# A change to a kernel

A Trainium2 kernel in raw Bass. Each change is traced through the code before it is run; then its result is given, and at the end why.

## The inputs

From the reference program:

~~~python
D_MODEL = 2048
BATCH = 1
SEQ = 256
DEPTH = 2
N_EVEN = (DEPTH + 1) // 2
N_ODD = DEPTH // 2
N_MEM = 256
ROPE_THETA = 500000.0
ROT_FRAC = 4
EPS = 1e-6
Q_BLOCK = 128
MLA_HEADS = 8
MLA_Q_RANK = 512
MLA_KV_RANK = 256
MLA_NOPE = 128
MLA_ROPE = 64
MLA_V = 128
MOBA_HEADS = 8
MOBA_DH = 128
MOBA_BLOCK = 256
MOBA_TOPK = 3
MOBA_QCHUNK = 32
SWA_HEADS = 16
SWA_KV_HEADS = 2
SWA_DH = 64
SWA_WINDOW = 128
DIL_HEADS = 6
DIL_DH = 128
DIL_PATTERNS = ((128, 1), (512, 4), (2048, 16))
MEM_HEADS = 4
MEM_DH = 128
MEMQ_W = MEM_HEADS * MEM_DH
EVEN_VW = MLA_HEADS * MLA_V + MOBA_HEADS * MOBA_DH + MEMQ_W
EVEN_SPLITS = (MLA_Q_RANK, MLA_KV_RANK, MLA_ROPE, 3 * MOBA_HEADS * MOBA_DH, MEMQ_W, EVEN_VW)
EVEN_IN = sum(EVEN_SPLITS)
ODD_VW = SWA_HEADS * SWA_DH + DIL_HEADS * DIL_DH + MEMQ_W
ODD_SPLITS = ((SWA_HEADS + 2 * SWA_KV_HEADS) * SWA_DH, 3 * DIL_HEADS * DIL_DH, MEMQ_W, ODD_VW)
ODD_IN = sum(ODD_SPLITS)
GRID_W = 64
CTX_LEN = 256
N_MIXERS = 2
N_LRU = (DEPTH + 1) // 2
def setup_inputs(seed=0):
    out = dict(first_inputs(seed))
    for name, value in second_inputs(seed + 1).items():
        if name != "x":
            out[name + "_2"] = value
    return out
def setup_inputs(seed=0):
    import zlib
    import numpy as np
    out = dict(_drawn_inputs(seed))
    spreads = {}
    factors = {'ev_norm_g': 8.0,
     'ev_q_norm_g': 8.0,
     'ev_kv_norm_g': 8.0,
     'ev_mem_norm_g': 8.0,
     'od_norm_g': 8.0,
     'od_sinks': 33.362,
     'od_mem_norm_g': 8.0,
     'final_norm_g': 2.807,
     'lru_conv_b_2': 3.117,
     'lru_gate_b_2': 25.695,
     'att_q_norm_2': 8.0,
     'att_k_norm_2': 8.0,
     'att_lambda_2': 6.981,
     'att_subln_2': 4.822}
    for name, (base, spread) in spreads.items():
        noise = np.random.default_rng([zlib.crc32(name.encode()), seed]).standard_normal(out[name].shape)
        drawn = base * np.exp(spread * noise) if base else spread * noise
        out[name] = __import__('jax').numpy.asarray(drawn.astype(out[name].dtype))
    for name, factor in factors.items():
        out[name] = (out[name] * factor).astype(out[name].dtype)
    return out
~~~

## The kernel

This version passes the check below. Parts that the changes do not touch are left out, as marked.

~~~python
import math
from contextlib import ExitStack
import numpy as np
import concourse.bass as bass
from concourse import mybir
F32 = mybir.dt.float32
F32R = mybir.dt.float32r
ACT = mybir.ActivationFunctionType
ALU = mybir.AluOpType
AX = mybir.AxisListType.X
P = 128
SEQ = 256
D = 2048
KT = D // P
# ... lines 15 to 47 left out
CHUNK = 512
SLOTS = 8
HIS = 4
UNIT = 2 * CHUNK
CONSTS = {}
MASKW = P + SEQ
def _lay_consts():
    at = 0
    for name, width in (("ident", P), ("axial", TT * 2 * 64), ("mla", TT * 4 * 32), ("r32", TT * 4 * 16),
                        ("r16", TT * 4 * 8), ("causal", MASKW), ("swa", MASKW), ("dil", MASKW)):
        CONSTS[name] = (at, width)
        at += width
    return at
NCONST = _lay_consts()
NCONST_ALL = CONSTS["mla"][0]
def shape_constants():
    out = np.zeros((P, NCONST), np.float32)
    def put(name, a):
        at, width = CONSTS[name]
        out[:, at:at + width] = a.reshape(P, width)
# ... lines 68 to 102 left out
for _t, _tile in enumerate(VECTORS):
    _row = 0
    for _name, _, _n in _tile:
        VEC_AT[_name] = VEC_COL[_t] + _row
# ... lines 107 to 156 left out
def lay_turns(first, plan, units):
    turns, at = [], 0
    for j, (heads, i, counts, pairs) in enumerate(plan):
        gaps = []
        for count, p in zip(counts, pairs):
            gaps.append(with_mod(units[at:at + count], p))
            at += count
        turns.append(Turn(first + j, heads, i, gaps))
    assert at == len(units)
# ... lines 166 to 216 left out
for _stage, _n in (("od_out", 36), ("lru_in", 64), ("lru_out", 40), ("att_in", 128), ("att_out", 32)):
    for _u in range(_n):
        _queue([(_stage, _u)])
        if _stage == "att_in" and _u >= 32 and _u % 32 in GATE_BEHIND:
            _queue([("gate_mod", _u // 32 * 8 - 8 + _u % 32 // 2)])
POS = {unit: at for at, unit in enumerate(RING)}
assert len(POS) == len(RING)
UNIT0 = {stage: POS[stage, 0] for stage in ("od_out", "lru_in", "lru_out", "att_in", "att_out")}
LO_BY = []
def shared_lo(name, u):
    return name == "lru_out" and u < 2 or u % 2 == 1 and (name == "lru_out" and u >= 32 or name == "att_in" and u < 16)
SPLIT_BEFORE = []
_made = [0, 0]
for _name, _u in RING:
    SPLIT_BEFORE.append(sum(_made))
# ... lines 232 to 242 stand in the diff
    n = ATT_SPLIT * ((i if isinstance(i, int) else 0) + 1) + u
    return POS["att_in", n] if n < ATT_SPLIT * GROUPS else POS["att_out", n - ATT_SPLIT * GROUPS]
def used_by(U):
    return 2 if U + 1 < len(RING) and RING[U + 1][0] == "gate_mod" else 1
ROWS_BEFORE = {4: (0, 1), 6: (2, 3), 7: (4, 5)}
def split_behind(U):
    return min(SPLIT_BEFORE[U + 1] + HIS, SPLIT_BEFORE[U + AHEAD + 1])
CHUNK_UNITS = {"uq": 2, "ukv": 1, "ev_out": 10, "od_out": 9}
def units_of(stage):
    return CHUNK_UNITS.get(stage, 8)
def multiplied(stage, c):
    return max(POS[stage, u] for u in range(c * units_of(stage), (c + 1) * units_of(stage))) + 1
def unit_width(stage, u):
    if stage == "ev_a" and u >= 8:
        return 2 * (EV_LAT - EV_CKV)
    return 2 * (OD_IN % CHUNK) if stage == "od_c" else UNIT
# ... lines 259 to 262 left out
for _g, _chunk in enumerate(EVICTED):
# ... lines 264 to 303 left out
YT = [("ev", p, 4 + j % 4) for j, p in enumerate((8, 9))] + [("ev", p, 2 + p % 2) for p in (4, 5, 6, 7)] + [("ev", p, 6 + p % 2) for p in range(4)] \
    + [("od", p, (0, 4, 5, 2, 4, 5, 2, 4, 5)[p]) for p in range(9)]
YT_AT = {(layer, p): j for j, (layer, p, _) in enumerate(YT)}
# ... lines 307 to 312 left out
def build(nc, t, consts, out):
    ctx = ExitStack()
    with ctx:
        def sb(name, shape, dtype=F32, owner=ctx):
            return owner.enter_context(nc.sbuf_tensor(name, shape, dtype))
        def sem(name):
            return ctx.enter_context(nc.semaphore(name))
        PS = ctx.enter_context(nc.psum_tensor("ps", [P, 8, CHUNK], F32))
        X = sb("x_res", [P, TT, D])
        CST = sb("consts", [P, NCONST_ALL])
        GT = sb("vectors_t", [P, VEC_COL[-1]])
        CS = sb("cond_t", [P, 2 * KT + 32])
        SEL = sb("row_sums", [P, 1])
        MODT = sb("mod_t", [P, 2, 48, 2])
        BC = sb("bcast", [P, 272])
        ST = sb("stats", [P, 9, 4])
        HS = sb("head_stats", [P, 2, 16])
        SC = sb("scalars", [P, 512])
        with ExitStack() as as_landed:
            RA = sb("ring", [P, SLOTS, UNIT], owner=as_landed)
        WL = sb("ring_lo", [P, SLOTS, UNIT], F32R)
        WH = sb("ring_hi", [P, HIS, UNIT], F32R)
        with ExitStack() as first:
            MKVB = sb("mem_kv", [P, 2 * TT * 2 * MEMW], owner=first)
            with ExitStack() as start:
                MEMB = sb("mem_rows", [P, TT * D], owner=start)
                M1H = sb("mem_hi", [P, KT * SEQ], F32R, owner=start)
                M1L = sb("mem_lo", [P, KT * SEQ], F32R, owner=start)
                GRB = sb("vector_rows", [P, 4 * P], owner=start)
            HB = sb("proj", [P, 12800], owner=first)
            ATH = sb("act_hi", [P, 22 * SEQ], F32R, owner=first)
# ... lines 344 to 352 stand in the diff
            return WH[:, SPLIT_BEFORE[U] % HIS, 0:n]
        def low(U, n=UNIT):
            return WL[:, U % SLOTS, 0:n]
        def const(name):
            at, width = CONSTS[name]
            if at < NCONST_ALL:
                return CST[:, at:at + width]
            return CSTA[:, at - NCONST_ALL:at - NCONST_ALL + width]
        def vec(name, k=0, n=1):
            return GT[:, VEC_AT[name] + k:VEC_AT[name] + k + n]
        def at(v, i=None, per=0):
            return v if i is None else i * per + v
# ... lines 365 to 379 left out
        JUNK_A = AR[:, 3072:3072 + D]
# ... lines 381 to 387 left out
        S = a_s.rearrange("p (a c) -> p a c", a=2)
# ... lines 389 to 392 left out
        XN, CN, CX = (BUF[:, j * TT * D:(j + 1) * TT * D].rearrange("p (t d) -> p t d", t=TT) for j in range(3))
        FG = BUF[:, 12288:12288 + D]
        TMP_B = BUF[:, 14336:16384].rearrange("p (j c) -> p j c", j=4)
        YL = BUF[:, 0:KT * 2 * SEQ].rearrange("p (k s) -> p k s", s=2 * SEQ)
        l_xc, l_gw, l_ri, SG, l_hs, LAF, LWF = carve(BUF, 8192, (1024, 1024, 2048, 512, 1024, 1024, 1024))
        XC = l_xc.rearrange("p (b c s) -> p b c s", b=2, c=2)
        GW = l_gw.rearrange("p (b j d) -> p b j d", b=2, j=4)
        RI = l_ri.rearrange("p (j s) -> p j s", j=4)
        HSC = l_hs.rearrange("p (d s) -> p d s", d=2)
        LTMP = l_hs
        LA = LAF.rearrange("p (d s) -> p d s", d=2)
        LW = LWF.rearrange("p (d s) -> p d s", d=2)
        LTAB = SC[:, 164:164 + 18 * 12].rearrange("p (k j) -> p k j", j=12)
        BV = SC[:, 380:404].rearrange("p (b j) -> p b j", b=2)
        NSINK = SC[:, 404:436].rearrange("p (h t) -> p h t", t=TT)
        NLAM = SC[:, 436:437]
        CZ = SC[:, 0:(KT + 1) * MOD_COLS - 2]
        SQX, SQL, SQC, SQG = (SC[:, j:j + 8].rearrange("p (t c) -> p t c", t=TT) for j in (72, 56, 64, 80))
        XG, JUNK_C = XN, BUF[:, 16384:16384 + CHUNK]
        MSC = SC[:, 440:504]
# ... lines 413 to 420 stand in the diff
        RV = d_v.rearrange("p (t c) -> p t c", t=4)
        RG = d_g.rearrange("p (t c) -> p t c", t=2)
        DYT = d_y.rearrange("p (k s) -> p k s", s=SEQ)
        DQK = d_qkt.rearrange("p (h c) -> p h c", h=4)
        DE = d_e.rearrange("p (a c s) -> p a c s", a=2, c=2)
        DPT = d_pt.rearrange("p (a c) -> p a c", a=2)
        OS = d_os.rearrange("p (t c) -> p t c", t=TT)
        GACC = d_y[:, 3 * 1024:3 * 1024 + CHUNK]
        DSQ = BUF[:, 13312:16384]
        DT1, DT2 = d_qkt[:, 0:512], d_qkt[:, 512:1024]
        DS48, DS8 = SC[:, 0:48], SC[:, 48:56]
        DYH, DYL = FTH[:, :, 0:SEQ], FTL[:, :, 0:SEQ]
        s_mem = [sem(f"mem_landed{q}") for q in range(4)]
        s_first_rows = sem("first_vector_rows_loaded")
        s_const, s_consta, s_rows, s_x, s_bc, s_ctx, s_fg, s_cx2, s_out = map(sem, (
            "const_loaded", "first_const_loaded", "vector_rows_loaded", "x_loaded", "bcast_loaded",
            "ctx_loaded", "final_g_loaded", "ctx_loaded_again", "out_stored"))
        s_w = [sem(f"weights_landed{j}") for j in range(SLOTS)]
        s_hi, s_lo, s_lop, s_wused = map(sem, ("weights_hi", "weights_lo_by_vector", "weights_lo_by_gpsimd", "weight_units_used"))
        s_vt, s_vec, s_cond, s_cs, s_cz = map(sem, ("vectors_transposed", "vectors_ready", "cond_hi", "cond_ready", "cond_spaced"))
        s_sq, s_sqc, s_ms, s_rt, s_rs = map(sem, ("squares_summed", "chunk_squares_summed", "mean_square", "root_taken", "rstd_ready"))
        s_xn, s_xt, s_tmp, s_xh, s_xl = map(sem, ("rows_normalized", "rows_transposed", "features_scaled", "features_hi", "features_lo"))
        s_gd, s_ge, s_rh, s_re = map(sem, ("chunk_first_tile_done", "chunk_evicted", "residual_gated", "residual_added"))
        s_rope, s_kpe, s_kpt = map(sem, ("rope_done", "kpe_transposed", "kpe_ready"))
        s_kd, s_kdt, s_kts, s_t1, s_qk, s_sc, s_sm, s_mx, s_ex, s_pt, s_pe, s_o, s_rl, s_ys, s_yt, s_yh, s_ye = map(sem, (
            "swa_keys_doubled", "swa_keys_transposed", "swa_keys_ready", "head_qk_transposed", "head_qk_ready", "head_scores",
            "head_masked", "head_max", "head_exp", "head_p_transposed", "head_p_ready", "head_out", "head_recip", "head_y",
            "y_pair_transposed", "y_pair_hi", "y_pair_lo"))
        s_sk, s_sk2, s_l2 = map(sem, ("sink_shifted", "sink_max", "sink_added"))
        s_mods, s_modt, s_modd, s_msc = map(sem, ("mod_rows_ready", "mod_summed", "mod_ready", "mod_scale_ready"))
        s_gm, s_gsum = map(sem, ("gate_mod_step", "gate_summed"))
        s_dve = sem("vector_step")
        s_lam, s_exl, s_ltab, s_xg, s_xn0, s_xn1 = map(sem, (
            "lru_decay_ready", "lru_exp_ready", "lru_table_ready", "x_times_final_g", "rows0_chunk_normalized", "rows1_chunk_normalized"))
# ... lines 455 to 460 stand in the diff
        s_yhi, s_ylo = map(sem, ("y_hi", "y_lo"))
        s_dg, s_gb, s_gbe = map(sem, ("gate_diag", "gate_bcast", "gate_bcast_ready"))
        s_dqe, s_dstep, s_tstep, s_pstep, s_dm, s_dp0, s_qn = map(sem, (
            "diff_chunk_evicted", "diff_head_step", "diff_tail_step", "diff_prep_step", "diff_qk_ms", "diff_qk_root", "diff_qk_normal"))
        s_e1, s_e2, s_e3, s_e4, s_e5, s_e8, s_e9, s_e10, s_e11, s_oe = map(sem, (
            "diff_qk_transposed", "diff_qk_ready", "diff_scores", "diff_max", "diff_exp", "diff_weights",
            "diff_w_transposed", "diff_w_ready", "diff_o", "diff_o_ready"))
        s_om, s_or, s_oy, s_dyt, s_dye = map(sem, ("diff_o_ms", "diff_o_root", "diff_y", "diff_y_transposed", "diff_y_ready"))
        s_osq = sem("diff_o_square")
        N_CONST_BC = 5
        S_ROWS = 16 * sum(len(tile) for tile in VECTORS[1:])
        OUT_AHEAD = 6
        OUT_UNITS = ([(c, u) for c in range(2) for u in range(OUT_AHEAD)] + [(c, u) for c in range(2) for u in range(OUT_AHEAD, 8)]
                     + [(c, u) for c in range(2, 4) for u in range(8)])
        OUT_DONE = [max(j for j, unit in enumerate(OUT_UNITS) if unit[0] == c) + 1 for c in range(4)]
        OUT_FILL = ((0, 1), (2,), (3,), (4,), (5,), (6,), (7,), (8, 9))
        block = ctx.enter_context(nc.Block())
        def landed(U, i=None, per=0):
            return at(16 * (U // SLOTS + 1), i, 16 * per // SLOTS)
        def lo_made(U, i=None, per=0, turns=0):
            pool, before = LO_BY[U]
            per = ATT_SPLIT if per == ATT_RING else per
            return s_lop if pool else s_lo, at(before + 1 - turns * per, i, per)
        def raw_free(U, i=None, per=0, turns=0):
            return s_wused, at(U + 1 - turns * per, i, per)
        @block.sync
        def _(sp):
# ... lines 488 to 496 left out
            def chunk_loop(stage, w, col0, count):
                for u in range(KT // 2):
                    unit(UNIT0[stage] + u, w, u * 2, 2, col0, CHUNK)
                with sp.Fori(1, count) as i:
                    for u in range(KT // 2):
                        unit(UNIT0[stage] + u, w, u * 2, 2, i * CHUNK + col0, CHUNK, i, KT // 2)
# ... lines 503 to 516 left out
            for U, (stage, u) in enumerate(RING[:FIRST_LOOPED]):
# ... lines 518 to 521 left out
                if U == 7:
                    for v, tile in enumerate(VECTORS[1:], 1):
# ... lines 524 to 544 left out
            def lru_units(i):
                loop = i is not None
                for b in range(2):
                    n = sp.snap(i * 2 + b) if loop else b
                    for part in range(2):
                        for half in range(2):
                            U = UNIT0["lru_in"] + b * 4 + part * 2 + half
                            unit(U, lw, half * 8, 8, i * 256 + (part * D + b * P) if loop else part * D + b * P, P, i, 8 if loop else 0)
# ... lines 553 to 556 left out
                    for d in range(2):
                        for g in range(2):
                            sp.dma_start(GW[:, b, d * 2 + g, :], gwv[:, d, g, bass.ds(n, 1), :]).then_inc(s_gw[b], 16)
# ... lines 560 to 563 left out
            for u in range(KT // 2):
                unit(UNIT0["lru_out"] + 32 + u, t["lru_w_out_2"][0], u * 2, 2, 3 * CHUNK, CHUNK)
            def att_units(i=None):
                for j in range(4):
                    for u in range(8):
                        n = j * 8 + u
                        unit(POS["att_in", n] if i is None else POS["att_in", ATT_SPLIT + n] - ATT_RING, t["att_w_in_2"][0], u * 2, 2,
                             j * D if i is None else i * CHUNK + j * D, CHUNK, i, ATT_RING)
                        if i is not None and n in GATE_BEHIND:
                            unit(POS["gate_mod", n // 2] - ATT_RING, t["mod_w_2"][1], n // 2 * 2, 2, i * CHUNK + (2 * D - CHUNK), CHUNK, i, ATT_RING)
# ... lines 574 to 576 left out
            for j, (c, u) in enumerate(OUT_UNITS[:16]):
                unit(UNIT0["att_out"] + j, t["att_w_out_2"][0], u * 2, 2, c * CHUNK, CHUNK)
            with sp.Fori(2, 4) as i:
                for u in range(8):
                    unit(UNIT0["att_out"] + u, t["att_w_out_2"][0], u * 2, 2, i * CHUNK, CHUNK, i, 8)
# ... lines 582 to 593 left out
        def _(pe):
            def split_ready(U, i=None, per=0):
                pe.wait_ge(*lo_made(U, i, per))
            def multiply(U, k0, nk, kt, n, tiles, x, i=None, per=0, hold=None, order=None, tile_done=None):
                split_ready(U, i, per)
                stage, g = RING[U - GATE_TAKEN] if U >= GATE_TAKEN else (None, 0)
                if stage == "gate_mod":
                    pe.wait_ge(s_gm, at(2 * g + 2, i, 16))
                k_first, k_last = order or (0, kt - 1)
                wh, wl = (w.rearrange("p (k n) -> p k n", k=nk) for w in (high(U, nk * n), low(U, nk * n)))
                for m, bank in tiles:
                    if hold is not None and m in hold:
                        pe.wait_ge(*hold[m])
                    for k in range(k0, k0 + nk):
                        xh, xl = x(k, m)
                        for j, (a, w) in enumerate(((xh, wh), (xh, wl), (xl, wh))):
# ... lines 610 to 613 left out
            def product(stage, c, kt, n, tiles, x, i=None, per=0):
                units = -(-kt // 2)
                for u in range(units):
                    multiply(UNIT0[stage] + c * units + u, 2 * u, min(2, kt - 2 * u), kt, n, tiles, x, i, per)
# ... lines 618 to 790 left out
            for u in range(8):
# ... lines 792 to 794 left out
                if u == 4:
                    pe.wait_ge(s_rows, S_ROWS)
                    for v, rows in enumerate(VEC_ROWS[1:], 1):
# ... lines 798 to 902 left out
            def lru_first(part, half, lat):
                U = UNIT0["lru_in"] + part * 2 + half
                split_ready(U)
# ... lines 906 to 912 left out
                for k in range(8):
# ... lines 914 to 916 left out
                    for j, (W, x) in enumerate(((high(U), FTH), (high(U), FTL), (low(U), FTH))):
                        mm = pe.matmul(PS[:, part * 2, tokens], W[:, k * P:(k + 1) * P], x[:, kk, tokens],
# ... lines 919 to 924 left out
                to_features(tiles_of(XN), 2 * c, 2)
            lru_first(0, 1, 0)
            lru_first(1, 1, 0)
            lru_first(0, 0, 0)
            lru_normal(0)
            lru_first(1, 0, 0)
            lru_normal(1)
            lru_normal(2)
            lru_first(0, 0, 1)
            lru_normal(3)
            lru_first(0, 1, 1)
            lru_first(1, 0, 1)
# ... lines 937 to 948 stand in the diff
                pe.wait_ge(s_xc, n(1))
                for part in range(2):
                    if part:
# ... lines 952 to 958 stand in the diff
                            for j, (W, x) in enumerate(((high(U), FTH), (high(U), FTL), (low(U), FTH))):
                                mm = pe.matmul(PS[:, part * 2 + b, :], W[:, w], x[:, kk, :],
                                               start=(kk == 0 and j == 0), stop=(kk == KT - 1 and j == 2))
                        mm.then_inc(s_wused, 1)
            features_ready()
            lru_gates(0)
            lru_products(1)
            lru_gates(1)
            with pe.Fori(1, KT // 2) as i:
                for b in range(2):
                    lru_products(b, i)
                    lru_gates(b, i)
            def gate_row(j, bank, held):
# ... lines 972 to 974 left out
                for k in range(4):
                    mm = pe.matmul(PS[:, bank, k * P:(k + 1) * P], ONES, DIAG(j)[:, k, :], start=True, stop=True)
# ... lines 977 to 984 left out
            for u in range(8):
# ... lines 986 to 989 left out
                multiply(UNIT0["lru_out"] + u, 2 * u, 2, KT, CHUNK, all_tiles(0), lru_y,
# ... lines 991 to 993 left out
            for u in range(8):
                multiply(UNIT0["lru_out"] + 8 + u, 2 * u, 2, KT, CHUNK, all_tiles(1), ft,
# ... lines 996 to 1004 left out
            for u in range(8):
                multiply(UNIT0["lru_out"] + 32 + u, 2 * u, 2, KT, CHUNK, [(0, 0), (1, 1)], ft)
# ... lines 1007 to 1129 left out
            def out_unit(j):
# ... lines 1131 to 1133 left out
                multiply(UNIT0["att_out"] + j, 2 * u, 2, KT, CHUNK, [(m, 2 * ((c + 1) % 2) + m) for m in range(TT)], att_y,
                         tile_done=s_gd if j == len(OUT_UNITS) - 1 else None)
            last = GROUPS - 1
            for s in range(8):
# ... lines 1138 to 1141 left out
                for n, j in enumerate(OUT_FILL[s]):
# ... lines 1143 to 1171 left out
        def _(act):
# ... lines 1173 to 1176 left out
            def hi(U, n=UNIT, i=None, per=0):
                act.wait_ge(s_w[U % SLOTS], landed(U, i, per))
                if SPLIT_BEFORE[U] >= HIS:
                    act.wait_ge(s_wused, at(SPLIT_UNITS[SPLIT_BEFORE[U] - HIS] + 1, i, per))
                act.copy(high(U, n), raw(U, n)).then_inc(s_hi, 1)
            def his(stage, units, n=UNIT, i=None, per=0):
                for u in units:
                    hi(UNIT0[stage] + u if i is not None else POS[stage, u], n, i, per)
# ... lines 1185 to 1194 left out
            def squares(r, rows, junk):
                for j, row in enumerate(rows):
# ... lines 1197 to 1250 left out
            def y_hi_of(layer, p):
                j = YT_AT[layer, p]
                act.wait_ge(s_yt, j + 1)
                act.copy(ATH[:, 2 * p * SEQ:(2 * p + 2) * SEQ], PS[:, YT[j][2], :]).then_inc(s_yh, 1)
            def head_turn(turn):
                h, n0 = turn.heads, 2 * turn.number
                for a in range(1 if h.pair else 2):
                    act.wait_ge(s_t1, n0 + a + (2 if h.pair else 1))
                    w = SEQ if h.pair else 2 * SEQ
                    ins = act.copy(QKT[:, a, 0:w], PS[:, 4 + a, 0:w])
                    if h is MLA:
                        ins = act.copy(QRT[0:ROPE, a, 0:SEQ], PS[0:ROPE, 6 + a, 0:SEQ])
# ... lines 1263 to 1338 left out
            for j, (first, end) in enumerate(((0, MLA_QR), (0, MLA_QR), (EV_CKV, EV_KPE), (EV_CKV, EV_KPE))):
# ... lines 1340 to 1376 left out
            act.copy(a_kt, PS[:, 5, :]).then_inc(s_kts, 1)
# ... lines 1378 to 1384 left out
            act.dma_start(CX, t["ctx_2"].rearrange("b (t p) d -> p (b t) d", p=P)).then_inc(s_ctx, 16)
            act.dma_start(FG, t["final_norm_g"].unsqueeze(0).to_broadcast([P, D])).then_inc(s_fg, 16)
            O = SPLIT_BEFORE[UNIT0["od_out"]]
            hi_to(O + 13)
            act.wait_ge(s_ctx, 16)
            squares(4, token_tiles(CX), BUF[:, 14336:16384])
# ... lines 1391 to 1421 left out
            def rows1_normalized(c):
                cols = slice(c * CHUNK, (c + 1) * CHUNK)
                act.activation(XN[:, 1, cols], XG[:, 1, cols], ACT.Copy, scale=ST[:, 5, 3:4]).then_inc(s_xn1, 1)
            rows1_normalized(0)
            rows1_normalized(1)
            scale_features(mod_scale(0), mod_shift(0, 0), TMP_B, 0, 2)
            rows1_normalized(2)
            scale_features(mod_scale(0), mod_shift(0, 0), TMP_B, 2, 2)
            rows1_normalized(3)
            scale_features(mod_scale(0), mod_shift(0, 0), TMP_B, 4, 4)
            his("lru_in", range(4, 8))
            act.sem_inc(s_sg, 1)
# ... lines 1434 to 1439 stand in the diff
                act.wait_ge(s_y, n(2))
                for j in range(4):
                    act.activation(RI[:, j, :], PS[:, 4 + j, :], ACT.Sigmoid, bias=BV[:, b % 2, 5 + j:6 + j])
                act.activation(SG, PS[:, 2 + b % 2, :], ACT.Sigmoid).then_inc(s_sg, 1)
                act.wait_ge(s_sg, n(2))
                for d in range(2):
                    act.activation(LA[:, d, :], RI[:, 2 * d, :], ACT.Exp, scale=BV[:, b % 2, 9 + d:10 + d])
                for d in range(2):
                    ins = act.activation(LW[:, d, :], RI[:, 2 * d, :], ACT.Tanh, scale=BV[:, b % 2, 9 + d:10 + d])
                ins.then_inc(s_ab, 1)
                early = 1 if i is not None else 2
                for u in range(early):
                    hi(ahead + u, UNIT, i, 8)
# ... lines 1453 to 1458 stand in the diff
                act.wait_ge(s_wused, UNIT0["lru_out"])
                y_hi(0, 2, FTH, YL)
                act.wait_ge(s_gt, KT)
                act.wait_ge(s_b, KT - 1)
                for j in range(4):
                    act.activation(RI[:, j, :], PS[:, 4 + j, :], ACT.Sigmoid, bias=BV[:, 1, 5 + j:6 + j]).then_inc(s_ri, 1)
                act.wait_ge(s_y, KT + 1)
                act.activation(SG, PS[:, 3, :], ACT.Sigmoid).then_inc(s_sg, 1)
                y_hi(2, 6, FTH, YL)
                act.wait_ge(s_sg, KT + 1)
                for d in range(2):
                    act.activation(LA[:, d, :], RI[:, 2 * d, :], ACT.Exp, scale=BV[:, 1, 9 + d:10 + d])
                for d in range(2):
                    ins = act.activation(LW[:, d, :], RI[:, 2 * d, :], ACT.Tanh, scale=BV[:, 1, 9 + d:10 + d])
                ins.then_inc(s_ab, 1)
                his("lru_out", [4])
                y_hi(8, 4, FTH, YL)
                act.wait_ge(s_w2, KT)
# ... lines 1477 to 1482 stand in the diff
            lru_block(KT - 2, UNIT0["lru_out"])
            last_lru_block()
            def gate_rows_out(dest, j, bank):
                act.wait_ge(s_gb, j + 1)
                act.copy(dest[:, j % 4 * CHUNK:(j % 4 + 1) * CHUNK], PS[:, bank, :]).then_inc(s_gbe, 1)
# ... lines 1488 to 1496 stand in the diff
            def lru_squares(c):
                act.wait_ge(s_re, RES0["lru_out"] + c + 1)
                chunk_squares(X, SQL, c, BUF[:, 7680:8192])
                chunk_squares(CX, SQC, c, BUF[:, 7680:8192])
            for c in range(2, 4):
                his("lru_out", range(8 * c, 8 * c + 8))
                lru_squares(c - 2)
            his("lru_out", range(32, 35))
            lru_squares(2)
            his("lru_out", [35])
            act.wait_ge(s_re, RES0["lru_out"] + 4)
            chunk_squares(X, SQL, 3, BUF[:, 7680:8192])
# ... lines 1509 to 1519 left out
            chunk_squares(CX, SQC, 3, BUF[:, 7680:8192])
            his("att_in", [4])
            root(8, 2)
            def att_hi(i, units):
                for u in units:
                    hi(att_at(i, u), UNIT, None if isinstance(i, int) else i, ATT_RING)
            def take_chunk(i, part, dest, tiles, bank, silu=False):
# ... lines 1527 to 1530 left out
                for m in range(tiles):
                    ins = act.activation(dest[:, m, :], PS[:, bank + m, :], ACT.Silu) if silu else act.copy(dest[:, m, :], PS[:, bank + m, :])
# ... lines 1533 to 1539 left out
            def weights_out(i, s):
                act.wait_ge(s_e9, i * 8 + (s + 1))
                act.copy(DPT[:, s % 2, :], PS[:, 6, :]).then_inc(s_e10, 1)
# ... lines 1543 to 1545 left out
            def outputs_out(i, bank):
                act.wait_ge(s_dyt, i + 1)
                for j in range(2):
                    y = DYT[:, 4 * i + 2 * j:4 * i + 2 * j + 2, :] if isinstance(i, int) else DYT[:, bass.ds(i * 4 + 2 * j, 2), :]
                    ins = act.copy(y, PS[:, bank + j, :].rearrange("p (k s) -> p k s", k=2))
                ins.then_inc(s_dye, 1)
            def qk_out(i, j):
                act.wait_ge(s_e1, i * 4 + (j + 5))
                act.copy(DQK[:, j, 0:CHUNK], PS[:, 2, :])
                act.copy(DQK[:, j, CHUNK:CHUNK + SEQ], PS[:, 3, 0:SEQ]).then_inc(s_e2, 1)
# ... lines 1556 to 1608 left out
            def output_squares(s):
                act.wait_ge(s_oe, last * 8 + s + 1)
                g = s % 2 * 4 + s // 2
                act.activation(BUF[:, 1920:2048], OS[:, s % 2, s // 2 * P:(s // 2 + 1) * P], ACT.Square, accum_out=DS8[:, g:g + 1]).then_inc(s_osq, 1)
# ... lines 1613 to 1632 left out
            for q in range(2):
                k = 2 * OUT_AHEAD + 2 * q
                act.wait_ge(s_dyt, GROUPS + q)
                act.copy(DYH[:, k:k + 2, :], PS[:, 6 + q, :].rearrange("p (k s) -> p k s", k=2)).then_inc(s_yhi, 2)
# ... lines 1637 to 1640 left out
        def _(dve):
# ... lines 1642 to 1646 left out
            def lo(U, n=UNIT, i=None, per=0):
                dve.wait_ge(s_hi, at(SPLIT_BEFORE[U] + 1, i, ATT_SPLIT if per == ATT_RING else per))
                dve.tensor_tensor(out=low(U, n), in0=raw(U, n), in1=high(U, n).bitcast(F32),
                                  op=ALU.subtract).then_inc(s_lo, 1)
            def los(stage, units, n=UNIT, i=None, per=0):
                for u in units:
                    U = UNIT0[stage] + u if i is not None else POS[stage, u]
                    if i is not None or not LO_BY[U][0]:
                        lo(U, n, i, per)
            made = [0]
            def lo_to(end):
                for s in range(made[0], end):
                    U = SPLIT_UNITS[s]
                    lo(U, unit_width(*RING[U]))
# ... lines 1661 to 1668 left out
            def mean_square_of_chunks(r, sums_of, summed):
                dve.wait_ge(s_sqc, summed)
                link(dve.tensor_reduce(ST[:, r, 0:TT], sums_of, AX, ALU.add))
                dve.tensor_scalar(ST[:, r, 0:TT], ST[:, r, 0:TT], 1.0 / D, EPS, ALU.mult, ALU.add).then_inc(s_ms, 1)
# ... lines 1673 to 1676 left out
            def split_features(dest_hi, dest_lo, tmp, first=0, count=8, off=0):
                for j in range(first, first + count):
# ... lines 1679 to 1686 left out
                    dve.tensor_tensor(out=dest_lo(j + off), in0=src, in1=h.bitcast(F32), op=ALU.subtract).then_inc(s_xl, 1)
# ... lines 1688 to 1764 left out
            def y_lo_of(layer, p):
# ... lines 1766 to 1768 left out
                dve.tensor_tensor(out=ATL[:, cols], in0=PS[:, YT[j][2], :], in1=ATH[:, cols].bitcast(F32), op=ALU.subtract).then_inc(s_ye, 1)
            def head_turn(turn):
# ... lines 1771 to 1773 left out
                for a in range(2):
# ... lines 1775 to 1788 left out
                    if h.pair:
# ... lines 1790 to 1795 left out
                        ins = dve.tensor_tensor(out=SN[:, a, :], in0=NM[:, a, :], in1=nsink, op=ALU.subtract)
# ... lines 1797 to 1846 left out
            for v, rows in enumerate(VEC_ROWS[1:], 1):
# ... lines 1848 to 1852 left out
            mean_square(0, [(2, D)])
# ... lines 1854 to 1865 left out
            for u in range(16, 24):
                split_features(x_hi, x_lo, TMP_X, u - 16, 1)
                lo_to(5 + u)
                if u == 22:
                    mean_square(1, [(2, D)])
# ... lines 1871 to 1873 left out
            link(dve.tensor_tensor(out=SC[:, 66:67], in0=SC[:, 65:66], in1=SC[:, 64:65], op=ALU.subtract))
# ... lines 1875 to 1942 left out
            mean_square(3, [(2, D)])
# ... lines 1944 to 1961 left out
            def normalized(dest, rows, r, cols=slice(0, D)):
# ... lines 1963 to 1966 left out
            O = SPLIT_BEFORE[UNIT0["od_out"]]
# ... lines 1968 to 1970 left out
            mean_square(4, [(2, D)])
# ... lines 1972 to 1974 left out
            normalized(CN, CX, 4)
# ... lines 1976 to 1995 left out
            link(dve.tensor_scalar(a, a, 1.0 / D, EPS, ALU.mult, ALU.add))
            link(dve.reciprocal(a, a))
            link(dve.tensor_tensor(out=of_g, in0=of_g, in1=a, op=ALU.mult))
            link(dve.tensor_scalar(of_g, of_g, 1.0 / D, EPS, ALU.mult, ALU.add))
# ... lines 2000 to 2012 left out
            split_features(part(FTH, 1), part(FTL, 1), TMP_B, 4, 4)
            dve.sem_inc(s_xn, 1)
            dve.memset(ONES, 1.0)
            def conv(n, b):
                dve.wait_ge(s_wused, n(0) * 4 + (UNIT0["lru_in"] + 2))
                dve.wait_ge(s_bv, n(1))
                u = PS[:, b, :].rearrange("p (c s) -> p c s", c=2)
                xc = XC[:, b, :, :]
                taps = BV[:, b, :]
                dve.tensor_scalar(xc, u, taps[:, 2:3], taps[:, 4:5], ALU.mult, ALU.add).then_inc(s_cv, 1)
                for step, (j, first, end) in enumerate(((0, 2, SEQ), (1, 1, SEQ), (3, 0, SEQ - 1))):
                    dve.wait_ge(s_cv, n(0) * 3 + (step + 1))
# ... lines 2025 to 2030 stand in the diff
                dve.wait_ge(s_w2a, n(1))
                dve.scalar_tensor_tensor(out=LWF, in0=LTMP, scalar=1.0, in1=LWF, op0=ALU.add, op1=ALU.mult).then_inc(s_w2, 1)
                dve.tensor_tensor(out=SG, in0=PS[:, 2 + b, :], in1=SG, op=ALU.mult).then_inc(s_gs, 1)
            def recur(n):
                dve.wait_ge(s_sqr, n(1))
                dve.wait_ge(s_ix, n(1))
                dve.tensor_tensor(out=LW[:], in0=LW[:], in1=RI[:, 1::2, :], op=ALU.mult).then_inc(s_b, 1)
                dve.wait_ge(s_b, n(1))
                scan = lambda h, first, end, step, h0: dve.tensor_tensor_scan(
                    out=HSC[:, h, first:end][:, ::step], data0=LA[:, h, first:end][:, ::step], data1=LW[:, h, first:end][:, ::step],
                    initial=h0, op0=ALU.mult, op1=ALU.add)
                scan(0, 0, 2 * SEQ, 1, 0.0)
# ... lines 2043 to 2050 left out
            def y_lo(first, count, dest_hi, dest_lo, src, base):
                for k in range(first, first + count):
                    dve.wait_ge(s_yhi, base + k + 1)
                    dve.tensor_tensor(out=dest_lo[:, k, :], in0=src[:, k, :], in1=dest_hi[:, k, :].bitcast(F32),
                                      op=ALU.subtract).then_inc(s_ylo, 1)
            def gate_diagonals(j, layer, w):
                if j >= 2:
                    dve.wait_ge(s_gb, j - 1)
                for k in range(4):
                    ins = dve.tensor_scalar(DIAG(j)[:, k, :], ident, MODT[:, layer, 2 * KT + 4 * (j % 4) + k, w:w + 1], None, ALU.mult)
                ins.then_inc(s_dg, 1)
            def block_n(b, i=None):
                return lambda plus: b + plus if i is None else i * 2 + (b + plus)
# ... lines 2064 to 2069 stand in the diff
            with dve.Fori(0, KT // 2 - 1) as i:
# ... lines 2071 to 2079 stand in the diff
            los("lru_out", [3])
            y_lo(2, 6, FTH, FTL, YL, 0)
            for j in range(2):
                gate_diagonals(j, 0, 0)
            decays(block_n(KT - 1), 1)
            los("lru_out", [4])
            y_lo(8, 4, FTH, FTL, YL, 0)
            los("lru_out", [5])
            recur(block_n(KT - 1))
            los("lru_out", [6])
            y_lo(12, KT - 13, FTH, FTL, YL, 0)
            los("lru_out", [7])
            y_lo(KT - 1, 1, FTH, FTL, YL, 0)
# ... lines 2093 to 2106 left out
            def lru_residual(c, first=0, count=4, again=0):
                tiles = [CX[:, 0, :], CX[:, 1, :], X[:, 0, :], X[:, 1, :]][first:first + count]
                gated_residual("lru_out", c, multiplied("lru_out", c + again), tiles, [G_CTX, G_CTX, G_LAT, G_LAT][first:first + count],
                               4 * ((c + 1) % 2) + first, 8, BUF[:, 4096:6144], again)
# ... lines 2111 to 2114 left out
            dve.wait_ge(s_cx2, 16)
# ... lines 2116 to 2126 left out
            normalized(XN, X, 7, slice(0, D // 2))
            normalized(XN, X, 7, slice(D // 2, D))
# ... lines 2129 to 2139 left out
            normalized(CN, CX, 8)
# ... lines 2141 to 2149 left out
            def att_lo(i, units):
                for u in units:
                    U = att_at(i, u)
                    if not LO_BY[U][0]:
                        lo(U, UNIT, None if isinstance(i, int) else i, ATT_RING)
# ... lines 2155 to 2328 left out
            for q in range(2):
                k = 2 * OUT_AHEAD + 2 * q
                dve.wait_ge(s_yhi, KT + k + 2)
                dve.tensor_tensor(out=DYL[:, k:k + 2, :], in0=PS[:, 6 + q, :].rearrange("p (k s) -> p k s", k=2),
                                  in1=DYH[:, k:k + 2, :].bitcast(F32), op=ALU.subtract).then_inc(s_ylo, 2)
            los("att_out", [2 * OUT_AHEAD + 3])
            def att_residual(c):
                gated_residual("att_out", c, UNIT0["att_out"] + OUT_DONE[c], [X[:, 0, :], X[:, 1, :]], [G_ATT, G_ATT], 2 * ((c + 1) % 2), 12,
                               BUF[:, 13312:14336])
            def last_residual(tt):
                if tt == 0:
                    dve.wait_ge(s_gd, len(EVICTED) + 1)
                gated_residual("att_out", 3, UNIT0["att_out"] + OUT_DONE[3] - (1 - tt), [X[:, tt, :]], [G_ATT], tt, 12,
                               BUF[:, 13312 + tt * CHUNK:13824 + tt * CHUNK], tt)
# ... lines 2343 to 2352 left out
        def _(pool):
            def weights_lo(U, i=None):
                pool.wait_ge(s_hi, at(SPLIT_BEFORE[U] + 1, i, 8))
                pool.tensor_tensor(out=low(U), in0=raw(U), in1=high(U).bitcast(F32),
                                   op=ALU.subtract).then_inc(s_lop, 1)
# ... lines 2358 to 2364 left out
            def lru_ix(b, i=None):
                pool.wait_ge(s_sg, at(b + 2, i, 2))
                for d in range(2):
                    ins = pool.tensor_tensor(out=RI[:, 2 * d + 1, :], in0=RI[:, 2 * d + 1, :],
                                             in1=XC[:, b % 2, :, :].rearrange("p c s -> p (c s)"), op=ALU.mult)
                ins.then_inc(s_ix, 1)
            pool.wait_ge(s_fg, 16)
            for c in range(3):
                cols = slice(c * CHUNK, (c + 1) * CHUNK)
                pool.wait_ge(s_re, RES0["od_out"] + c + 1)
                for tt in range(TT):
                    ins = pool.tensor_tensor(out=XG[:, tt, cols], in0=X[:, tt, cols], in1=FG[:, cols], op=ALU.mult)
                ins.then_inc(s_xg, 1)
            pool.wait_ge(s_ltab, 1)
            for b in range(2):
                block_vectors(b, b)
            for b in range(2):
                for u in range(4):
                    weights_lo(UNIT0["lru_in"] + 4 * b + u)
# ... lines 2384 to 2391 stand in the diff
            for u in range(2):
                weights_lo(UNIT0["lru_out"] + u)
            lru_ix(KT - 1)
            for stage, units in (("lru_out", range(33, 40, 2)), ("att_in", range(1, 16, 2))):
                for u in units:
                    weights_lo(POS[stage, u])
_INS = ("x", "mem", "ev_norm_g", "ev_w_in", "ev_q_norm_g", "ev_w_uq", "ev_kv_norm_g", "ev_w_ukv", "ev_mem_norm_g",
        "ev_w_mem_kv", "ev_w_out", "od_norm_g", "od_w_in", "od_sinks", "od_mem_norm_g", "od_w_mem_kv", "od_w_out",
        "final_norm_g", "c_2", "ctx_2", "c_ctx_2", "mod_w_2", "mod_b_2", "norm_g_2", "lru_w_in_2", "lru_conv_w_2",
        "lru_conv_b_2", "lru_gate_w_2", "lru_gate_b_2", "lru_lambda_2", "lru_w_out_2", "att_w_in_2", "att_q_norm_2",
        "att_k_norm_2", "att_lambda_2", "att_subln_2", "att_w_out_2")
def kernel(**inputs):
    import concourse.bacc as bacc
# ... lines 2405 to 2413 left out
    out = nc.dram_tensor("out", (1, SEQ, D), F32, kind="ExternalOutput").ap()
    build(nc, args, consts, out)
    return run_bass_kernel_spmd(nc, [arrays], core_ids=[0]).results[0]["out"]
~~~

## The check

Each version is built for the chip and then run in the instruction-level simulator with its race detector on. The run must end, and the outputs must be finite and agree with the reference within bounds. A version can fail by a data race, a semaphore race, a deadlock, NaN or inf, wrong values, a read of memory that it has not written, or a refusal by the build. The simulator fills memory that was never written with NaN and refuses most reads of bytes that still belong to an earlier tile. The race detector takes semaphore waits and drains, with what follows from them, as order. Queue order serves between TensorE's matmuls and transposes, except in the row-tile case below; on another engine it does not order a compute instruction's write after an earlier compute instruction's read, whatever the distance. It also counts as data races, when nothing orders them, two engines on one PSUM bank and 32-partition quadrant, reads included; two matmuls from different row tiles of one tiling mode into one bank and quadrant; and two Pool instructions in which different Q7 cores both read or both write the same 16 partitions, the cores being counted from each operand's start partition. A wait on an engine's compute instruction covers its earlier compute instructions. Most reads of SBUF or PSUM bytes last written under another tensor's name are refused, padding included.

## Change 1, to the kernel above

~~~diff
--- before.py
+++ after.py
@@ -232,11 +232,12 @@
     if _name in ("mod", "gate_mod"):
         LO_BY.append(None)
         continue
-    _pool = _name == "lru_in" or shared_lo(_name, _u)
+    _pool = _name == "lru_in" and _u < 8 or shared_lo(_name, _u)
     LO_BY.append((_pool, _made[_pool]))
     _made[_pool] += 1
 SPLIT_UNITS = [U for U, by in enumerate(LO_BY) if by is not None]
 AHEAD = 5
+GATES_AT = 15872
 ATT_RING, ATT_SPLIT = 40, 32
 GATE_TAKEN = 1
 def att_at(i, u):
@@ -344,9 +345,13 @@
             ATL = sb("act_lo", [P, 22 * SEQ], F32R, owner=first)
             AR = sb("arena", [P, 5120], owner=first)
             CSTA = sb("consts_first", [P, NCONST - NCONST_ALL], owner=first)
+        with ExitStack() as as_gates:
+            sb("second_block_head", [P, GATES_AT], owner=as_gates)
+            GX = sb("gate_split", [P, 3 * CHUNK], F32R, owner=as_gates)
         BUF = sb("second_block", [P, 17536])
         FTH = sb("features_hi", [P, KT, 2 * SEQ], F32R)
         FTL = sb("features_lo", [P, KT, 2 * SEQ], F32R)
+        GWL = sb("gate_weights_lo", [P, 4, P], F32R)
         def raw(U, n=UNIT):
             return RA[:, U % SLOTS, 0:n]
         def high(U, n=UNIT):
@@ -413,8 +418,10 @@
         G_LAT, G_CTX, G_ATT = BUF[:, 12288:14336], BUF[:, 14336:16384], BUF[:, 0:D]
         TMP_G = G_LAT.rearrange("p (j c) -> p j c", j=4)
         ONES = BUF[:, 17408:17536]
+        XCH, XCL = GX[:, 0:CHUNK], GX[:, CHUNK:2 * CHUNK]
+        GWH = GX[:, 2 * CHUNK:3 * CHUNK].rearrange("p (j d) -> p j d", j=4)
         def DIAG(j):
-            first = (16384 if j < 8 else D) + (j % 2) * 512
+            first = (9216, 8192)[j] if j < 2 else (16384 if j < 8 else D) + (j % 2) * 512
             return BUF[:, first:first + 512].rearrange("p (k d) -> p k d", k=4)
         d_qk, d_v, d_g, d_y, d_qkt, d_e, d_pt, d_os = carve(BUF, 0, (3072, 2048, 1024, 4096, 3072, 2048, 1024, 1024))
         RQK = d_qk.rearrange("p (t c) -> p t c", t=6)
@@ -455,6 +462,7 @@
         SQUARED = np.cumsum([2, 2, 4, 2, 2]).tolist()
         s_gw = [sem(f"gate_weights_landed{b}") for b in range(2)]
         s_ri = sem("last_gates_taken")
+        s_gxh, s_gxl = map(sem, ("gate_operands_hi", "gate_operands_lo"))
         s_cv, s_xc, s_gt, s_sg, s_gs, s_ab, s_w2a, s_w2, s_sqr, s_ix, s_b, s_sn, s_hsum, s_y, s_bv = map(sem, (
             "lru_conv_tap", "lru_conv", "lru_gates", "lru_sigmoids", "lru_silu", "lru_a", "lru_a2", "lru_1ma2", "lru_sqrt",
             "lru_ix", "lru_b", "lru_scan", "lru_sum", "lru_y", "lru_block_vectors"))
@@ -937,12 +945,11 @@
             lru_first(1, 1, 1)
             def lru_gates(b, i=None):
                 n = lambda plus: at(b + plus, i, 2)
-                pe.wait_ge(s_xc, n(3))
-                pe.wait_ge(s_gw[b], at(64, i, 64))
+                pe.wait_ge(s_gxl, n(1))
                 pe.wait_ge(s_sg, n(1))
                 for j in range(4):
-                    mm = pe.matmul(PS[:, 4 + j, :], GW[:, b, j, :], XC[:, b, :, :].rearrange("p c s -> p (c s)"),
-                                   start=True, stop=True)
+                    for k, (W, x) in enumerate(((GWH, XCH), (GWH, XCL), (GWL, XCH))):
+                        mm = pe.matmul(PS[:, 4 + j, :], W[:, j, :], x, start=(k == 0), stop=(k == 2))
                 mm.then_inc(s_gt, 1)
             def lru_products(b, i=None):
                 n = lambda plus: at(b + plus, i, 2)
@@ -952,7 +959,10 @@
                         pe.wait_ge(s_gs, n(1))
                     for half in range(2):
                         U = UNIT0["lru_in"] + b * 4 + part * 2 + half
-                        split_ready(U, i, 8)
+                        if i is None:
+                            split_ready(U)
+                        else:
+                            pe.wait_ge(*lo_made(U + 8, i, 8, 1))
                         for k in range(8):
                             w = slice(k * P, (k + 1) * P)
                             kk = half * 8 + k
@@ -1434,6 +1444,11 @@
             def y_hi(first, count, dest, src):
                 for k in range(first, first + count):
                     act.copy(dest[:, k, :], src[:, k, :]).then_inc(s_yhi, 1)
+            def gate_hi(m, b, loaded):
+                act.wait_ge(s_gw[b], loaded)
+                act.copy(GWH, GW[:, b, :, :]).then_inc(s_gxh, 1)
+                act.wait_ge(s_xc, m(3))
+                act.copy(XCH, XC[:, b, :, :].rearrange("p c s -> p (c s)")).then_inc(s_gxh, 1)
             def lru_block(b, ahead, i=None):
                 n = lambda plus: b + plus if i is None else i * 2 + (b + plus)
                 act.wait_ge(s_gt, n(1))
@@ -1453,6 +1468,8 @@
                 act.wait_ge(s_w2, n(1))
                 act.activation(LWF, LWF, ACT.Sqrt, scale=-1.0).then_inc(s_sqr, 1)
                 for u in range(early, 4):
+                    if u == 2:
+                        gate_hi(lambda plus: n(plus + 1), (b + 1) % 2, 64 * (KT // 2) if i is None else i * 64 + 64 * (1 + b))
                     hi(ahead + u, UNIT, i, 8)
             def last_lru_block():
                 act.activation(SC[:, 438:439], ident[:, 0:1], ACT.Sigmoid)
@@ -1477,6 +1494,7 @@
                 act.activation(LWF, LWF, ACT.Sqrt, scale=-1.0).then_inc(s_sqr, 1)
                 his("lru_out", [5])
                 y_hi(12, KT - 13, FTH, YL)
+            gate_hi(lambda plus: plus, 0, 64)
             with act.Fori(0, KT // 2 - 1) as i:
                 for b in range(2):
                     lru_block(b, UNIT0["lru_in"] + 8 + 4 * b, i)
@@ -1488,9 +1506,10 @@
             his("lru_out", range(6, 8))
             act.wait_ge(s_y, KT + 2)
             y_hi(KT - 1, 1, FTH, YL)
-            act.dma_start(CX, t["ctx_2"].rearrange("b (t p) d -> p (b t) d", p=P)).then_inc(s_cx2, 16)
             for j in range(8):
                 gate_rows_out(G_LAT if j < 4 else G_CTX, j, j % 4)
+                if j == 1:
+                    act.dma_start(CX, t["ctx_2"].rearrange("b (t p) d -> p (b t) d", p=P)).then_inc(s_cx2, 16)
                 if j % 2:
                     his("lru_out", {1: (8, 9), 3: (10,), 5: (11,), 7: ()}[j])
             his("lru_out", range(12, 16))
@@ -2025,6 +2044,12 @@
                     ins = dve.scalar_tensor_tensor(out=xc[:, :, first:end], in0=u[:, :, first + j - 2:end + j - 2], scalar=taps[:, j:j + 1],
                                                    in1=xc[:, :, first:end], op0=ALU.mult, op1=ALU.add)
                     ins.then_inc(s_cv if step < 2 else s_xc, 1)
+            def gate_lo(n, b):
+                dve.wait_ge(s_gxh, n(0) * 2 + 1)
+                dve.tensor_tensor(out=GWL[:], in0=GW[:, b, :, :], in1=GWH.bitcast(F32), op=ALU.subtract)
+                dve.wait_ge(s_gxh, n(0) * 2 + 2)
+                dve.tensor_tensor(out=XCL, in0=XC[:, b, :, :].rearrange("p c s -> p (c s)"), in1=XCH.bitcast(F32),
+                                  op=ALU.subtract).then_inc(s_gxl, 1)
             def decays(n, b):
                 dve.wait_ge(s_ab, n(1))
                 dve.tensor_tensor(out=LTMP, in0=LAF, in1=LAF, op=ALU.mult).then_inc(s_w2a, 1)
@@ -2064,6 +2089,7 @@
             for s, n in ((s_xc, 2), (s_gs, 2)):
                 dve.sem_inc(s, n)
             conv(block_n(0), 0)
+            gate_lo(block_n(0), 0)
             for tt in range(TT):
                 ins = dve.scalar_tensor_tensor(out=X[:, tt, :], in0=X[:, tt, :], scalar=ST[:, 5, tt:tt + 1], in1=FG, op0=ALU.mult, op1=ALU.mult)
             ins.then_inc(s_y, 2)
@@ -2071,9 +2097,14 @@
                 for b in range(2):
                     decays(block_n(b, i), b)
                     conv(block_n(b + 1, i), 1 - b)
+                    lo(UNIT0["lru_in"] + 8 + 4 * b, UNIT, i, 8)
+                    gate_lo(block_n(b + 1, i), 1 - b)
                     recur(block_n(b, i))
+                    for u in range(1, 4):
+                        lo(UNIT0["lru_in"] + 8 + 4 * b + u, UNIT, i, 8)
             decays(block_n(KT - 2), 0)
             conv(block_n(KT - 1), 1)
+            gate_lo(block_n(KT - 1), 1)
             recur(block_n(KT - 2))
             los("lru_out", [2])
             y_lo(0, 2, FTH, FTL, YL, 0)
@@ -2384,8 +2415,6 @@
             with pool.Fori(0, KT // 2 - 1) as i:
                 for b in range(2):
                     lru_ix(b, i)
-                    for u in range(4):
-                        weights_lo(UNIT0["lru_in"] + 4 * b + 8 + u, i)
                     pool.wait_ge(s_y, i * 2 + (b + 3))
                     block_vectors(b, i * 2 + (b + 2))
             lru_ix(KT - 2)
~~~

### Trace

1. The hunks, in order.
 - `LO_BY`: lru_in units from 8 on move from s_lop (Pool) to s_lo (Vector). `GATES_AT = 15872` is new.
 - Allocation: GX, 1536 columns behind a 15872-column filler, released before BUF; GWL is new, 512 columns.
 - Views XCH, XCL, GWH; DIAG(0) and DIAG(1) move to columns 9216 and 8192 of BUF.
 - Semaphores s_gxh, s_gxl.
 - PE: `lru_gates` makes three products per bank 4..7 and waits on s_gxl; `lru_products` waits on `lo_made(U + 8, i, 8, 1)` in the loop.
 - ACT: `gate_hi`, called before the loop and at u == 2; the second CX load moves after row j == 1.
 - DVE: `gate_lo`, and `lo` of the looped units.
 - Pool: the looped `weights_lo` goes.

2. Space. First-phase tensors, in columns: MKVB 4096 (with MEMW 512, a left-out value; a larger one only enlarges this phase), HB 12800, ATH 5632, ATL 5632, AR 5120, CSTA 256+128+64+1152 = 1600. That is 34880 columns, 139520 bytes. Second phase: BUF 17536, FTH 8192, FTL 8192, GWL 512 = 34432 columns, 137728 bytes. Both stand on the same base, so the old peak covers the new one. The filler plus GX end at 17408, inside BUF's 17536.

3. Where does GX lie? BUF columns 15872..17408: XCH to 16384, XCL to 16896, GWH to 17408. The carve from 8192 gives XC 8192..9216, GW ..10240, RI ..12288, SG ..12800, l_hs ..13824, LAF ..14848, LWF ..15872. LWF ends exactly where XCH begins, and ONES starts at 17408, where GWH ends. No live recurrence buffer is overlapped.

4. Earlier users of those bytes. TMP_B (14336..16384) meets XCH. Its last reader, `split_features(part(FTH, 1), part(FTL, 1), TMP_B, 4, 4)`, stands on DVE before conv(0), and ACT writes XCH only after `act.wait_ge(s_xc, m(3))`, which is 3: two from sem_inc and one from conv(0). JUNK_C meets XCL; ACT writes JUNK_C, and DVE writes XCL after s_gxh from later ACT copies. GWH lies on the first columns of ATH, read by od_out matmuls. Before gate_hi(0), ACT scales features that PE transposed after the final od_out chunk was multiplied, and matmuls complete in program order by the Trainium skill's TensorE page. The transposes' detailed waits are left out, but the data chain forces this order.

5. Counts of the gate operands. Each gate_hi adds 2 to s_gxh. gate_lo for block 0 waits 1 and 2; for block 1, 3 and 4; for block 15, 31 and 32. ACT in iteration i = 0, b = 0 prepares block 1: s_xc 4 (conv(1)), s_gw[1] 64. At b = 1 it prepares block 2: s_xc 5, s_gw[0] 128. At i = 6, b = 1 it prepares block 14: s_xc 17, s_gw[0] 64·8 = 512. The call `lru_block(KT - 2, ...)` prepares block 15: s_xc 18, s_gw[1] 512. PE waits s_gxl at b+1, or 2i+b+1 in its loop, matching one increment per block.

6. Are GWH, XCH, GWL and XCL overwritten while PE still reads? gate_hi for block n+1 runs after `act.wait_ge(s_gt, n(1))` in lru_block(n), so gates(n) are done. gate_lo(n+1) waits for s_gxh, which follows that. DVE's own reads in gate_lo(n) precede s_gxl, which precedes those gates. The GWL subtraction carries no increment, but the XCL one behind it does, and a wait covers earlier instructions of the engine. Ordered.

7. XC and GW reuse. conv(n+2) rewrites XC after s_bv, which Pool raises after s_y of block n; that follows s_gt, hence s_gxl and s_gxh. DVE's reads are thus ordered before its write by semaphores, not queue order. The wait before a GW reload stands in left-out lines; it had to follow the PE gate matmuls, and these now follow both GW readers through s_gxl.

8. Looped lo counts. lru_in units 8..63 have consecutive `before` values on s_lo. DVE makes 8, then 9..11, then 12, then 13..15, and at i = 6 reaches 56..63, in ring order. PE at i = 1, b = 0 waits before(8)+1−8+8 = before(8)+1; at i = 7, b = 1, u = 3 it waits before(15)+49, the count of unit 63. On s_lop, lru_in leaves 8, so lru_out units 0 and 1 need 9 and 10, which Pool makes next. Agreement.

9. Slots of the moved lo. low(U) shares eight slots with U−8. It waits for hi(U), and hi(U) waits until U−4 was used, so U−8 was used too. WH has four slots with that same wait. `raw` and `low` meet in place as for every other unit.

10. Can DVE's new waits close a cycle? Trip i = 0, b = 0:
 - decays(0) lets ACT take Sqrt.
 - conv(1) needs units 4 and 5 used, whose lo parts Pool makes.
 - lo(8) needs hi(8), which needs unit 4 used.
 - hi(9) needs unit 5 used; then gate_hi(1) needs conv(1), already done ahead of gate_lo(1) on DVE.
 - recur(0) needs s_sqr and s_ix, both independent of what follows.
 - lo(10) and lo(11) need units 6 and 7 used, by products(1) part 1, which waits s_gs 2, given by sem_inc.

 At trip b = 1, gates(1) have s_gxl 2; products(2) have lo 8..11, and s_gs 3 from decays(0). hi(12) needs unit 8 used, which is reachable. A middle trip, block n, repeats it: products(n+1) needs lo from iteration n−1, and that tail needs only products(n). Last: lo 60..63 come at i = 6, b = 1, products(15) follow, hi of lru_out 0 waits on unit 60, and gate_hi(15) comes after conv(15). No cycle.

11. Does DIAG(0) at 9216 (GW parity 0) or DIAG(1) at 8192 (XC parity 0) hit live data? Both are written after recur(14), whose s_ix wait covers Pool's read of XC[0]. decays(14) waits s_ab, which follows s_gt of block 14 and so every reader of GW[0] and XC[0]. No block 16 reloads them. DIAG(2) and DIAG(3) still take 16384 and 16896, over XCL and GWH. DIAG(2) waits s_gb 1 from a PE row issued after gates(15), so the last gate reads are complete.

12. CX spans 8192..12288 and would overwrite both diagonals. Its load now follows gate_rows_out(1), which waits s_gb 2, so PE has read both. The older guard `act.wait_ge(s_y, KT + 2)` still precedes it. DVE's s_cx2 wait comes later; rows 0 and 1 need only diagonals made before it, so the delay does not block.

13. Names. The PE reads GX and GWL only after writes under those names. G_CTX is fully rewritten by gate rows through BUF, and DIAG is written through BUF before PE reads it, so BUF reads of former GX bytes follow BUF writes.

14. Operands. All six gate operands are float32r, written as such by ACT copy or DVE subtract, in SBUF; shapes are [128,128] against [128,512] into one bank. start at k == 0 and stop at k == 2 accumulate hi·hi, hi·lo, lo·hi; each j has its own bank, so no group clears another's bits. Banks 4..7 still wait for s_sg of the preceding block. Dropping lo·lo loses a negligible term.

15. The riskiest new access is the write of GX over BUF's tail, with its later reuse by DIAG and G_CTX. `act.wait_ge(s_xc, m(3))` closes the front for XCH, s_gxh for XCL and the chain of step 4 for GWH; the s_gt/s_gb order closes the back. The left-out GW reload wait and other uses of those columns remain unseen. The forecast is that the version passes.

Verdict before the run: it passes the check (chance of passing: 83 in 100).

### Result

The version passed the check. It also gave the right result on a Trainium2 chip.

## Why change 1 passed

A near version failed with a data race:

~~~text
RaceCondition: Single-core race (core 0)
WRITE(features_hi) without proper synchronization with prior op READ(act_lo) which is PE instruction #5132, but this WRITE is only synchronized with PE instructions through #5126.
Prior Instruction I-7937 :  PE Matmult out=[dt.float32@ps_set+1024:[[4096, 128], [1, 512]]] in=[dt.float32r@ring_hi_set+3584:[[4096, 128], [1, 512]], dt.float32r@act_lo_set+3328:[[5632, 128], [1, 128]]] start_tensor_calc=False stop_tensor_calc=False tile_size=(128, 128) tile_position=(0, 0) 
[cut]
~~~

From that version to this one:

~~~diff
--- before.py
+++ after.py
@@ -348,8 +348,9 @@
         with ExitStack() as as_gates:
             sb("second_block_head", [P, GATES_AT], owner=as_gates)
-            GX = sb("gate_split", [P, 4 * CHUNK], F32R, owner=as_gates)
-        BUF = sb("second_block", [P, GATES_AT + 4 * CHUNK + P])
+            GX = sb("gate_split", [P, 3 * CHUNK], F32R, owner=as_gates)
+        BUF = sb("second_block", [P, 17536])
         FTH = sb("features_hi", [P, KT, 2 * SEQ], F32R)
         FTL = sb("features_lo", [P, KT, 2 * SEQ], F32R)
+        GWL = sb("gate_weights_lo", [P, 4, P], F32R)
         def raw(U, n=UNIT):
             return RA[:, U % SLOTS, 0:n]
@@ -417,7 +418,7 @@
         G_LAT, G_CTX, G_ATT = BUF[:, 12288:14336], BUF[:, 14336:16384], BUF[:, 0:D]
         TMP_G = G_LAT.rearrange("p (j c) -> p j c", j=4)
-        ONES = BUF[:, GATES_AT + 4 * CHUNK:GATES_AT + 4 * CHUNK + P]
+        ONES = BUF[:, 17408:17536]
         XCH, XCL = GX[:, 0:CHUNK], GX[:, CHUNK:2 * CHUNK]
-        GWH, GWL = (GX[:, j * CHUNK:(j + 1) * CHUNK].rearrange("p (j d) -> p j d", j=4) for j in (2, 3))
+        GWH = GX[:, 2 * CHUNK:3 * CHUNK].rearrange("p (j d) -> p j d", j=4)
         def DIAG(j):
             first = (9216, 8192)[j] if j < 2 else (16384 if j < 8 else D) + (j % 2) * 512
@@ -1506,7 +1507,8 @@
             act.wait_ge(s_y, KT + 2)
             y_hi(KT - 1, 1, FTH, YL)
-            act.dma_start(CX, t["ctx_2"].rearrange("b (t p) d -> p (b t) d", p=P)).then_inc(s_cx2, 16)
             for j in range(8):
                 gate_rows_out(G_LAT if j < 4 else G_CTX, j, j % 4)
+                if j == 1:
+                    act.dma_start(CX, t["ctx_2"].rearrange("b (t p) d -> p (b t) d", p=P)).then_inc(s_cx2, 16)
                 if j % 2:
                     his("lru_out", {1: (8, 9), 3: (10,), 5: (11,), 7: ()}[j])
@@ -2045,5 +2047,5 @@
             def gate_lo(n, b):
                 dve.wait_ge(s_gxh, n(0) * 2 + 1)
-                dve.tensor_tensor(out=GWL, in0=GW[:, b, :, :], in1=GWH.bitcast(F32), op=ALU.subtract)
+                dve.tensor_tensor(out=GWL[:], in0=GW[:, b, :, :], in1=GWH.bitcast(F32), op=ALU.subtract)
                 dve.wait_ge(s_gxh, n(0) * 2 + 2)
                 dve.tensor_tensor(out=XCL, in0=XC[:, b, :, :].rearrange("p c s -> p (c s)"), in1=XCH.bitcast(F32),
~~~

BUF stays `[P, 17536]`, so FTH and FTL do not move; this is where it could most easily have broken. The near version put GWL inside BUF: 15872+2048+128 = 18048 columns, pushing FTH up 512.

With MEMW 512 (left out), ATL starts at column 22528. The message's read at act_lo+3328 is feature tile 13, column 25856. The near FTH spans 18048..26240 and covers it, in its tile 15, first token half. Here FTH spans 17536..25728, so that same half lies on act_lo 2688..2944, tiles 10 and 11.

The message says the write is ordered only through #5126. Likely that is the last of the transposes behind unit 5 of the od_out chunk: #5132 is six later, and within a unit the sixth matmul is the low product of the second tile for m = 0. Tile 11 is then covered, tile 13 not. The write's own wait is in left-out lines.

GWL now stands behind FTL, which moves nothing else. The deciding rule comes from the check and the message: a write over bytes that PE reads under an old name needs a wait reaching that read.

The trace in hindsight. Steps 4 to 12 carry the forecast with ordered counts that recompute correctly. Step 2 notes that GX ends inside BUF's 17536, but the trace never says that this keeps FTH on its old bytes, the point the near version broke.

Step 13 skips GWL's old owner: with MEMW 512 it is `consts_first` columns 640..1152, causal and swa masks, whose readers are left out. The pass settles that for the simulator, as it does the GW reload wait of step 7. Steps 2 and 4 rest on MEMW, step 4 also on left-out transpose waits.

To carry over. When a buffer grows inside reused memory, recompute the columns of every tensor allocated after it, and check that the existing waits of its writers still cover the last reads of the older tensor now underneath.
